# A change to a kernel

A Trainium2 kernel in raw Bass. Each change is traced through the code before it is run; then its result is given, and at the end why.

## The inputs

From the reference program:

~~~python
D_MODEL = 1024
BATCH = 1
SEQ = 128
DEPTH = 1
DEC_BATCH = 1
DEC_SEQ = 256
PAST_LEN = 128
GRID_W = 64
D_CONV = D_MODEL
D_RNN = D_MODEL
N_RNN_HEADS = 8
RNN_HEAD_DIM = D_RNN // N_RNN_HEADS
CONV_MIX_W = 3
CONV_MIX_LEFT = 1
RNN_CONV_W = 4
RNN_CONV_LEFT = 2
RG_C = 8.0
N_GROUPS = 4
EXPERTS_PER_GROUP = 8
N_EXPERTS = N_GROUPS * EXPERTS_PER_GROUP
TOP_K = 2
D_EXPERT = 512
EPS = 1e-6
D_IN = 3 * D_CONV + 2 * D_RNN + 2 * D_MODEL
IN_SPLITS = (D_CONV, 2 * D_CONV, 3 * D_CONV, 3 * D_CONV + D_RNN, 3 * D_CONV + 2 * D_RNN,
             3 * D_CONV + 2 * D_RNN + D_MODEL)
F32 = jnp.float32
kernel_name = 'hybrid_conv_rglru_hmoe_diffusion_step'
~~~

The reference program's inputs, by name, type and shape:

~~~text
x_prompt: float32 [1, 128, 1024]
x_sample: float32 [1, 256, 1024]
state_rnn: float32 [1, 1, 2, 1024]
c: float32 [1, 1024]
c_ctx: float32 [1024]
w_ada: float32 [1, 1024, 6144]
b_ada: float32 [1, 6144]
g_norm1: float32 [1, 1024]
g_norm2: float32 [1, 1024]
w_in: float32 [1, 1024, 7168]
conv_w: float32 [1, 3, 1024]
w_conv_out: float32 [1, 1024, 1024]
rnn_conv_w: float32 [1, 4, 1024]
rnn_conv_b: float32 [1, 1024]
w_gate_a: float32 [1, 2, 8, 128, 128]
b_gate_a: float32 [1, 2, 1024]
w_gate_x: float32 [1, 2, 8, 128, 128]
b_gate_x: float32 [1, 2, 1024]
lam: float32 [1, 2, 1024]
w_rnn_out: float32 [1, 1024, 1024]
w_o: float32 [1, 1024, 1024]
w_router_group: float32 [1, 1024, 4]
b_router_group: float32 [1, 4]
w_router_expert: float32 [1, 1024, 32]
b_router_expert: float32 [1, 32]
w1: float32 [1, 32, 1024, 512]
w3: float32 [1, 32, 1024, 512]
w2: float32 [1, 32, 512, 1024]
g_final: float32 [1024]
~~~

## The kernel

This version passes the check below. Parts that the changes do not touch are left out, as marked.

~~~python
from contextlib import ExitStack
import concourse.bass as bass
from concourse import mybir
F32 = mybir.dt.float32
F32R = mybir.dt.float32r
U32 = mybir.dt.uint32
I32 = mybir.dt.int32
ALU = mybir.AluOpType
ACT = mybir.ActivationFunctionType
AX_X = mybir.AxisListType.X
P = 128
EPS = 1e-6
RG_C = 8.0
GRID_W = 64
def layer_program(nc, x_prompt, x_sample, state_rnn, c, c_ctx, w_ada, b_ada, g_norm1, g_norm2, w_in,
# ... lines 16 to 18 left out
    D = w_o.shape[1]
# ... lines 20 to 24 left out
    NG = w_router_group.shape[2]
    NE = w_router_expert.shape[2]
    EG = NE // NG
    FE = w1.shape[3]
    JF = FE // P
    assert NP_TOK == P and D == 1024 and FE == 512 and NS_TOK % GRID_W == 0
    CW = 512
# ... lines 32 to 37 left out
    BANKS = 8
# ... lines 39 to 43 left out
    CAP = 64
    OB = 4
    OC = (T - CAP) // OB
# ... lines 47 to 51 left out
    CVW, RCW, RCB, BGA, BGX, LAM, NPAR = 96, 120, 152, 160, 176, 192, 208
    NPA = 96
# ... lines 54 to 117 left out
    with ExitStack() as ctx:
        def sb(name, shape, dt=F32):
            return ctx.enter_context(nc.sbuf_tensor(name, shape, dt))
        def sem(name):
            return ctx.enter_context(nc.semaphore(name))
        CHUNK = 4 * KD * CW
        HALF = P // 2
        assert CAP == HALF
        TROWS = 80
        XW, ZW = KD * HALF, JF * HALF
# ... lines 128 to 144 left out
        x_T = over("x_T", "ra", [P, KD, HALF])
        zT_buf = over("zT_buf", "ra", [P, ZW], offset=4 * XW)
# ... lines 147 to 160 left out
        ident = sb("ident", [P, P])
        ones = sb("ones", [P, P])
        before = sb("before", [P, P])
# ... lines 164 to 188 left out
        weight_col = sb("weight_col", [CAP, 4])
# ... lines 190 to 193 left out
        bank = [ctx.enter_context(nc.psum_tensor(f"bank{i}", [P, 512], F32)) for i in range(BANKS)]
# ... lines 195 to 199 left out
        both = oh[:, 2 * n_oh:2 * n_oh + TT * NE].rearrange("p (t e) -> p t e", t=TT)
# ... lines 201 to 245 left out
        sil = lru[0:CAP, D + 3 * CW:D + 3 * CW + FE]
        z_rows = xcy[:, 2 * D:2 * D + FE]
        z = z_rows[0:CAP, :].rearrange("t (j p) -> t p j", j=JF)
# ... lines 249 to 251 left out
        oz = slot5[:, 0:JF * OT].rearrange("p (j t) -> p j t", j=JF)
        osil = slot5[:, JF * OT:JF * OT + OT]
# ... lines 254 to 328 left out
        xT_a = sem("x_blocks_by_scalar")
# ... lines 330 to 332 left out
        z_ready = sem("z_ready")
        zT_done = sem("z_transposed")
        zT_in = sem("zT_copied")
# ... lines 336 to 379 left out
        def quarter(q):
            n, m = SPLIT[q // CT], q % CT
            return slot_k(n)[:, :, m * P:(m + 1) * P], \
                subs[:, q % SUBS].rearrange("p x (k n) -> p x k n", k=KD)
        def wait_sub_free(eng, q):
            if q >= SUBS:
                wait_quarter_used(eng, q - SUBS)
        def wait_quarter_used(eng, q):
            kind, half = chunks[SPLIT[q // CT]]
            wait_tile(eng, (kind, CT * half + q % CT))
        def wait_split(eng, q):
            if q < SUBS:
                eng.wait_ge(first_lo, q + 1)
            else:
                eng.wait_ge(lo_p, q - SUBS + 1)
        def write_lo(eng, q, done):
            src, pair = quarter(q)
            eng.wait_ge(hi_ready, q + 1)
            eng.tensor_tensor(pair[:, 1], src, pair[:, 0].bitcast(F32), ALU.subtract).then_inc(done, 1)
        def wait_chunk(eng, n):
            eng.wait_ge(landed[n % SLOTS], 16 * (n // SLOTS + 1))
        def wait_chunk_used(eng, n):
            if chunks[n][0] == "ada":
                wait_tile(eng, ("adaR", chunks[n][1]))
            elif n < NSPLIT:
                if SPLIT.index(n) == 0:
                    wait_split(eng, SUBS - 1)
                wait_split(eng, 4 * SPLIT.index(n) + 3)
            else:
                wait_tile(eng, ("wo", TT - 1, chunks[n][1]))
        def chunk_src(kind, half):
            if kind == "ada":
                return ada_v[:, :, CW * half:CW * (half + 1)]
            if kind in U_COL:
                a = U_COL[kind] + CW * half
                return win_v[:, :, a:a + CW]
            src = {"ya": wco_v, "yb": wro_v, "wo": wo_v}[kind]
            return src[:, :, CW * half:CW * (half + 1)]
        def slot_k(n):
            return ring[:, n % SLOTS, :].rearrange("p (k n) -> p k n", k=KD)
        SPREAD = (3, 5, 7)
        FIRST_T = (4, 5)
        moe_slots = [ring[:, 0, :], ring[:, 1, :], slot5[:, :], slot7[:, :], slot6[:, :], ring[:, 2, :], ring[:, 3, :],
# ... lines 423 to 428 stand in the diff
        def wait_weights(eng, i, s, w):
            n = moe_slot(s, w)
            before_moe = N1 // SLOTS if n in IN_RING else 0
            eng.wait_ge(moe_landed[n], 16 * (i * (3 * LAP // MSLOTS) + (3 * s + w) // MSLOTS + 1 + before_moe))
        @block.sync
        def _(eng):
            def rows_of(dst, src, sem_):
                eng.dma_start(dst, src).then_inc(sem_, 16)
            eng.dma_start(x_in_rows[:, 0, :], x_prompt[0]).then_inc(x_in, 16)
            eng.dma_start(x_in_rows[:, 1:TT, :], x_sample[0].rearrange("(t p) d -> p t d", p=P)).then_inc(x_in, 16)
            b = par_rows[:, 1, :]
            o = CVW
            for src in (conv_w[0], rnn_conv_w[0]):
                n = src.shape[0] * KD
                rows_of(b[o - CVW:o - CVW + n, :], src.rearrange("w (r p) -> (w r) p", p=P), params_in[1])
                o += n
            rows_of(b[RCB - CVW:RCB - CVW + KD, :], rnn_conv_b[0].rearrange("(r p) -> r p", p=P), params_in[1])
            for at, src in ((BGA, b_gate_a), (BGX, b_gate_x), (LAM, lam)):
                rows_of(b[at - CVW:at - CVW + 2 * KD, :], src[0].rearrange("d (r p) -> (d r) p", p=P),
                        params_in[1])
            for n, (kind, half) in enumerate(chunks):
                if n == 12:
                    rows_of(wr[:, :, 0:NG], w_router_group[0].rearrange("(k p) n -> p k n", p=P), router_in)
                    rows_of(wr[:, :, NG:], w_router_expert[0].rearrange("(k p) n -> p k n", p=P), router_in)
                    rows_of(br[:, 0:NG], b_router_group[0].partition_broadcast(P), bias_in)
                    rows_of(br[:, NG:], b_router_expert[0].partition_broadcast(P), bias_in)
                if n == 6:
                    for x, src in enumerate((w_gate_a, w_gate_x)):
                        for d in range(2):
                            eng.dma_start(gw[:, x, d, :, :], src[0, d].rearrange("h i j -> i h j"))\
                                .then_inc(gate_w_in, 16)
                if n >= SLOTS:
                    wait_chunk_used(eng, n - SLOTS)
                eng.dma_start(slot_k(n), chunk_src(kind, half)).then_inc(landed[n % SLOTS], 16)
            wait_tile(eng, ("yb", KD - 1))
            eng.wait_ge(mod_out, 16)
            def load_mod(v, dst):
                eng.dma_start(dst, mod_rows_v[:, v, :].partition_broadcast(P)).then_inc(mod_in[v], 16)
            load_mod(0, G1)
            load_mod(2, A2)
            load_mod(1, B2)
            def load(e, s, w):
                n = moe_slot(s, w)
# ... lines 472 to 522 left out
            with eng.If(most > CAP):
                with eng.Fori(0, NE) as e:
# ... lines 525 to 527 left out
                    eng.dma_start(ring[:, 2, :].rearrange("p (j n) -> p j n", j=JF),
# ... lines 529 to 537 left out
        def _(eng):
            eng.memset(ident[:, :], 0.0).then_inc(consts, 1)
            eng.memset(ones[:, :], 1.0).then_inc(consts, 1)
            eng.wait_ge(consts, 2)
            eng.affine_select(out=ident[:, :], in_=ident[:, :], compare_op=ALU.not_equal, fill=1.0,
# ... lines 543 to 558 left out
            def weight_column(e, s):
                eng.tensor_copy(weight_col[:, s:s + 1], slot_weight[:, bass.ds(e, 1)]).then_inc(weight_cols, 1)
# ... lines 561 to 567 left out
            def times_gain(t, half):
                cols = slice(half * CW, (half + 1) * CW)
# ... lines 570 to 574 left out
            def token_rows(t):
# ... lines 576 to 578 left out
                eng.tensor_scalar(r[:, 50:52], r[:, 46:48], float(NE // 2), float(CAP - 1), ALU.is_ge, ALU.mult)
                then(eng.tensor_scalar(r[:, 52:54], r[:, 52:54], -1.0, None, ALU.add))
                for k in range(2):
                    eng.tensor_scalar(rank_oh[:, t, k, :, :], iota[:, 0:CAP].unsqueeze(1).to_broadcast([P, 2, CAP]),
                                      r[:, 52 + k:53 + k], r[:, 50 + k:51 + k], ALU.mult, ALU.add)
                for k in range(2):
                    last = eng.tensor_scalar(tok_oh[:, t, k, :], pick[:, t, k, :], tok[:, k, t:t + 1], None,
                                             ALU.mult)
                last.then_inc(places_ready, 1)
            steps = [0]
            def then(ins):
                ins.then_inc(step_p, 1)
                steps[0] += 1
                eng.wait_ge(step_p, steps[0])
            wait_read(eng, ("yb", KD - 1))
            eng.wait_ge(mod_in[2], 16)
            times_gain(0, 0)
            times_gain(0, 1)
            times_gain(1, 0)
            token_rows(0)
            times_gain(1, 1)
            times_gain(2, 0)
            token_rows(1)
            times_gain(2, 1)
            token_rows(2)
            wait_read(eng, ("list",))
            eng.wait_ge(flag_ready, 1)
            for t in range(TT):
                eng.wait_ge(h2_out[t], 16)
            token_column(0, 0)
            eng.wait_ge(xg_used, 1)
            gather(1, 1)
            token_column(1, 1)
            eng.wait_ge(slot_weights, 1)
            for e in range(2):
                weight_column(e, e)
            for e in range(2, 4):
                eng.wait_ge(xg_used, e - 1)
                gather(e, e % 2)
                token_column(e, e)
                weight_column(e, e)
            with eng.Fori(1, NE // 4) as i:
# ... lines 621 to 627 stand in the diff
            most = eng.value_load(flag[0:1, 0:1], min_val=0, max_val=T)
            with eng.If(most > CAP):
                eng.wait_ge(o_list, 1)
                with eng.Fori(0, NE) as e:
                    eng.wait_ge(o_end, e + 1)
                    for b in range(OB):
                        eng.tensor_copy(oidx[b][:, :], olist[:, b, bass.ds(e, 1)]).then_inc(o_idx, 1)
                    eng.wait_ge(o_idx, e * OB + OB)
                    eng.sem_inc(gathers_begun, 1)
                    for b in range(OB):
                        eng.indirect_dma_start(
                            out=oxg[0:OC, b, :], out_offset=None, in_=h2_dram[:, :],
                            in_offset=bass.IndirectOffsetOnAxis(ap=oidx[b][:, 0:1], axis=0),
                            bounds_check=T - 1, oob_is_err=False,
                        ).then_inc(o_xg_in, 16)
                eng.wait_ge(o_yout, 16 * NE * OB)
                eng.wait_ge(o_slots, 1)
                for t in range(TT):
                    for k in range(2):
                        eng.indirect_dma_start(
                            out=yg[:, t, k, :], out_offset=None, in_=oy_dram[:, :],
                            in_offset=bass.IndirectOffsetOnAxis(ap=oslot_u[:, t, k:k + 1], axis=0),
                        ).then_inc(o_yg_in[t], 16)
                eng.wait_ge(o_added, TT)
        @block.tensor
        def _(eng):
            def open_tile(name):
                n = N_OF[name]
                if n >= BANKS:
                    eng.wait_ge(bank_free[n % BANKS], n // BANKS)
                return bank[n % BANKS]
            def transpose_params(j):
                rows = (NPA, NPAR - NPA)[j]
                ps = open_tile(("par", j))
                eng.wait_ge(params_in[j], 16 * (7 if j == 0 else 6))
                eng.transpose(ps[:, 0:rows], par_rows[0:rows, j, :], ident[0:rows, 0:rows])\
                    .then_inc(tile_done, 1)
            def transpose_x(k):
                ps = open_tile(("xT", k))
                eng.wait_ge(xs_ready, TT)
                for t in range(TT):
                    mm = eng.transpose(ps[:, t * P:(t + 1) * P], xs[:, t, k * P:(k + 1) * P], ident[:, :])
# ... lines 670 to 679 left out
            def ada_columns(j):
                ps = open_tile(("adaC", j))
                rows = arow[:, j, :] if j < 4 else arow_late
                eng.wait_ge(selectors, 1)
                wait_read(eng, ("adaR", j))
                for m in range(CT):
                    mm = eng.matmul(ps[:, 2 * m:2 * m + 2], rows[:, m * P:(m + 1) * P], selc[:, :],
                                    start=True, stop=True)
                mm.then_inc(tile_done, 1)
            def transpose_mod():
# ... lines 690 to 693 left out
                eng.transpose(ps[0:2 * 4 * KD, 0:P], mod2[:, :, :, :].rearrange("p c v k -> p (c v k)"), ident[:, :])\
# ... lines 695 to 746 left out
            def constants(b, n):
                for _ in range(n):
                    eng.matmul(bank[b][:, 0:T], ones[:, :], iota[:, :], start=True, stop=True)
# ... lines 750 to 782 left out
            eng.transpose(ps[0:16, 0:P], stc[:, :], ident[:, :]).then_inc(tile_done, 1)
# ... lines 784 to 796 left out
            def transpose_x1(t, half):
                ps = open_tile(("x1T", t, half))
                eng.wait_ge(x1_ready, 2 * t + half + 1)
                for m in range(4):
                    k = 4 * half + m
                    mm = eng.transpose(ps[:, m * P:(m + 1) * P], x_rows[:, t, k * P:(k + 1) * P], ident[:, :])
# ... lines 803 to 812 left out
            def first_rows(t):
                ps = bank[N_OF[("x0",)] % BANKS]
# ... lines 815 to 818 left out
                for half in range(2):
                    mm = eng.matmul(ps[half * HALF:(half + 1) * HALF, :], sel[:, t, :], h2[:, t % 2, half * CW:(half + 1) * CW],
# ... lines 821 to 835 left out
            def list_tokens(ts):
                ps = bank[N_OF[("list",)] % BANKS]
# ... lines 838 to 847 left out
            def out_with_transposes(t, half, *blocks):
                out_rows(t, half, [("x1T", *b) for b in blocks])
# ... lines 850 to 865 left out
            wait_read(eng, ("rank", 1))
            rank_bank = N_OF[("rank", 1)] % BANKS
            constants(rank_bank, 2)
            rank_tokens(2)
            count_tokens()
            first_rows(2)
            constants(rank_bank, 1)
            def banks_read(which):
                for b in which:
                    uses = (len(stream) - b + BANKS - 1) // BANKS
                    eng.wait_ge(bank_free[b], uses)
            def transpose_rows(e, s, land):
                if land is not None:
                    eng.wait_ge(xg_in[s], land)
                else:
                    eng.wait_ge(x0_copied, 1)
                    banks_read((*FIRST_T, N_OF[("x0",)] % BANKS))
                into = (0, 1) if land is not None else FIRST_T
                rows = xg[:, s, :].rearrange("t (p k) -> t k p", k=KD)
                for k in range(KD):
                    b, m = k // 4, k % 4
                    mm = eng.transpose(bank[into[b]][:, m * P:m * P + TROWS], rows[0:TROWS, k, :], ident[0:TROWS, 0:TROWS])
                mm.then_inc(xg_used, 1)
            def sum_weights():
                eng.wait_ge(weights_ready, TT)
                for t in range(TT):
                    for k in range(2):
                        mm = eng.matmul(bank[7][0:CAP, 0:NE], rank_oh[:, t, k, 0, :], pick[:, t, k, :],
                                        start=(t == 0 and k == 0), stop=(t == TT - 1 and k == 1))
                mm.then_inc(weights_done, 1)
            def spread(i, s, e, bs):
                eng.wait_ge(y_lo_done, e + 1)
                eng.wait_ge(onehot_ready, e + 1)
                for b in bs:
                    t, half = b // 2, b % 2
                    if not (isinstance(i, int) and i == 0 and s == 0 and b < 3):
                        eng.wait_ge(gated, e * 6 + (b - 2))
                    elif b == 2:
                        eng.wait_ge(slot_weights, 1)
                    eng.matmul(bank[SPREAD[b % 3]][:, :], token_oh[s % 2][:, t * P:(t + 1) * P], y_hl[:, half, :],
                               start=True, stop=True).then_inc(spread_done, 1)
            def hidden(i, s, e, first, between, last):
# ... lines 908 to 914 stand in the diff
                else:
                    wait_weights(eng, i, s, 0)
                    wait_weights(eng, i, s, 1)
                w1_k, w3_k = (moe_slots[moe_slot(s, w)].rearrange("p (k n) -> p k n", k=KD) for w in range(2))
                ps = bank[2]
                for k in range(KD):
                    if k == 3:
                        between()
                    if last and k == KD // 2:
                        wait_weights(eng, i, s, 0)
                        wait_weights(eng, i, s, 1)
                    eng.matmul(ps[HALF:P, :], x_T[:, k, :], w1_k[:, k, :], start=(k == 0), stop=(k == KD - 1))
# ... lines 927 to 950 stand in the diff
                def spread_before(bs):
                    if not first:
                        spread(i if s else i - 1, (s - 1) % LAP, e - 1, bs)
                hidden(i, s, e, first, (lambda: list_tokens(range(2, 3))) if first else (lambda: spread_before(range(3))), last)
                if first:
                    banks_read(range(BANKS))
                    sum_weights()
                    constants(rank_bank, 2)
# ... lines 959 to 965 stand in the diff
            banks_read((2,))
            transpose_rows(0, 1, None)
            for s in range(LAP):
                expert(0, s)
            with eng.Fori(1, NE // LAP - 1) as i:
                for s in range(LAP):
                    expert(i, s)
            for s in range(LAP):
                expert(NE // LAP - 1, s, last=(s == LAP - 1))
            eng.wait_ge(last_y_ready, 1)
            eng.wait_ge(onehot_ready, NE)
# ... lines 977 to 983 stand in the diff
                rows = slice(half * HALF, (half + 1) * HALF)
                eng.matmul(bank[LAST_SPREAD[b]][:, :], picked[rows, t * P:(t + 1) * P], last_y[rows, :],
                           start=True, stop=True).then_inc(spread_done, 1)
            eng.wait_ge(flag_ready, 1)
            most = eng.value_load(flag[0:1, 0:1], min_val=0, max_val=T)
            with eng.If(most > CAP):
                eng.wait_ge(added, 6 * NE)
                for b in range(OB):
                    for t in range(TT):
                        for k in range(2):
                            eng.wait_ge(o_onehot, (b * TT + t) * 2 + k + 1)
                            mm = eng.matmul(bank[0][0:OC, b * NE:(b + 1) * NE],
                                            orank[:, b * OC:(b + 1) * OC], tok_oh[:, t, k, :],
                                            start=(t == 0 and k == 0), stop=(t == TT - 1 and k == 1))
                            mm.then_inc(o_table, 1)
                eng.wait_ge(o_list, 1)
                with eng.Fori(0, NE) as e:
                    eng.wait_ge(o_xg_in, e * (16 * OB) + 16 * OB)
                    for b in range(OB):
                        rows = oxg[0:OC, b, :].rearrange("t (p k) -> t k p", k=KD)
                        eng.wait_ge(o_xgT, e * (2 * OB) + 2 * b + 1)
                        for k in range(KD):
                            mm = eng.transpose(bank[k // 4][:, (k % 4) * OC:(k % 4 + 1) * OC],
                                               rows[:, k, :], ident[0:OC, 0:OC])
                        mm.then_inc(o_trans, 1)
                    eng.wait_ge(o_xgT, e * (2 * OB) + 2 * OB + 1)
                    eng.wait_ge(o_landed[0], e * 16 + 16)
                    eng.wait_ge(o_landed[1], e * 16 + 16)
                    for j in range(JF):
                        eng.wait_ge(o_z, e * JF + j + 1)
                        for m in range(2):
                            w = ring[:, m, :].rearrange("p (k n) -> p k n", k=KD)
                            for k in range(KD):
                                mm = eng.matmul(bank[2 + m][:, 0:OT], w[:, k, j * P:(j + 1) * P],
                                                oxgT[:, k, :], start=(k == 0), stop=(k == KD - 1))
                            mm.then_inc(o_prod, 1)
                    eng.wait_ge(o_z, e * JF + JF + 1)
                    eng.wait_ge(o_landed[2], e * 16 + 16)
                    w = ring[:, 2, :].rearrange("p (j n) -> p j n", j=JF)
                    for b in range(OB):
                        eng.wait_ge(o_y, e * (2 * OB) + 2 * b + 1)
                        for half in range(2):
                            for j in range(JF):
                                mm = eng.matmul(bank[4 + half][0:OC, :], oz[:, j, b * OC:(b + 1) * OC],
                                                w[:, j, half * 512:(half + 1) * 512],
                                                start=(j == 0), stop=(j == JF - 1))
                        mm.then_inc(o_down, 1)
        @block.scalar
        def _(eng):
# ... lines 1033 to 1037 left out
            def tile(name):
                n = N_OF[name]
                eng.wait_ge(tile_done, n + 1)
                return bank[n % BANKS], bank_free[n % BANKS]
            fed = [0]
            def feed(last_q):
                while fed[0] <= min(last_q, NQ - 1):
# ... lines 1045 to 1049 left out
                    eng.activation(pair[:, 0], src, ACT.Copy).then_inc(hi_ready, 1)
                    fed[0] += 1
            def ada_copy(j):
# ... lines 1053 to 1060 left out
                eng.activation(dst, ps[:, :], ACT.Copy).then_inc(free, 1)
# ... lines 1062 to 1087 left out
            for name, number in START[2:]:
                if name == "xT":
                    ps, free = tile(("xT", number))
                    eng.activation(xTr[:, number, :], ps[:, 0:T], ACT.Copy).then_inc(free, 1)
                elif name == "adaR":
                    ada_copy(number)
            for k in range(KD):
                eng.wait_ge(h_whole, k + 1)
                eng.activation(h_hl[:, 0, k, :], xTr[:, k, :], ACT.Copy).then_inc(act_hi, 1)
# ... lines 1097 to 1099 left out
            def copy_xr(h):
# ... lines 1101 to 1103 left out
                eng.activation(xrp[:, h % 2, 2:2 + NP_TOK], ps[:, 0:NP_TOK], ACT.Copy)
                eng.activation(xrp[:, h % 2, 2 + S0:2 + TG], ps[:, NP_TOK:T], ACT.Copy)\
# ... lines 1106 to 1138 left out
            def copy_c(half):
                for m in range(CT):
# ... lines 1141 to 1143 left out
                    eng.activation(cpad[:, m, 1:1 + NP_TOK], ps[:, 0:NP_TOK], ACT.Copy)
                    eng.activation(cpad[:, m, 2 + NP_TOK:].rearrange("p (r q) -> p r q", r=ROWS)[:, :, 0:GRID_W],
                                   ps[:, NP_TOK:T].rearrange("p (r q) -> p r q", r=ROWS), ACT.Copy)\
# ... lines 1147 to 1202 left out
            for kind, dst in (("ma", SA), ("mb", SB)):
                for k in range(KD):
# ... lines 1205 to 1209 left out
                    if kind == "mb":
                        eng.wait_ge(hg_ready, KD)
                        eng.activation(hs_hl[:, 0, k, :], hs[:, k, :], ACT.Copy).then_inc(act_hi, 1)
# ... lines 1213 to 1215 left out
            for k in range(KD):
                feed_behind("yb", k)
                if k == CT - 1:
                    ps, free = tile(("modT",))
                    eng.activation(mod_rows, ps[0:2 * 4 * KD, 0:P], ACT.Copy).then_inc(free, 1)
                    wait_read(eng, ("modT",))
                    eng.dma_start(mod_dram[:, :], mod_rows).then_inc(mod_out, 16)
                if k == 2:
                    for kk in range(KD):
                        wait_read(eng, ("b", kk))
                        eng.activation(h_hl[:, 0, kk, :], ya_in[:, kk, :], ACT.Copy).then_inc(act_hi, 1)
# ... lines 1227 to 1230 left out
            eng.activation(st_sb, ps[0:16, 0:P], ACT.Copy).then_inc(free, 1)
# ... lines 1232 to 1234 left out
            def x1_copy(t, half):
# ... lines 1236 to 1238 left out
                eng.activation(x1T[:, 4 * half:4 * half + 4, :].rearrange("p k t -> p (k t)"),
                               ps[:, :], ACT.Copy).then_inc(free, 1)
            def square(t):
                eng.wait_ge(x1_ready, 2 * t + 2)
                eng.activation(row_junk[:, :], x_rows[:, t, :], ACT.Square, accum_out=stat[:, 1, 0, t:t + 1])\
                    .then_inc(ssq_ready, 1)
            def root(t):
                eng.wait_ge(mean_ready, t + 2)
                eng.activation(stat[:, 1, 2, t:t + 1], stat[:, 1, 1, t:t + 1], ACT.Sqrt)\
                    .then_inc(rms_ready, 1)
            def store(t):
                eng.wait_ge(h2_ready, t + 1)
                eng.dma_start(h2_dram[t * P:(t + 1) * P, :], h2[:, t % 2, :]).then_inc(h2_out[t], 16)
            def top_exps(t):
                eng.wait_ge(tops_ready, t + 1)
                eng.activation(rt[:, t, 0:NG], lg[:, t, 0:NG], ACT.Exp, bias=rt[:, t, 32:33],
                               accum_out=rt[:, t, 33:34])
                eng.activation(rt[:, t, 34:35], rt[:, t, 35:36], ACT.Exp).then_inc(texp_ready, 1)
            square(0)
            root(0)
            x1_copy(0, 0)
            x1_copy(0, 1)
            square(1)
            root(1)
            store(0)
            x1_copy(1, 0)
            x1_copy(1, 1)
            store(1)
            x1_copy(2, 0)
            square(2)
            x1_copy(2, 1)
            root(2)
            store(2)
            ps, _ = tile(("x0",))
            eng.wait_ge(h2_out[1], 16)
            eng.activation(xg[0:CAP, 1, 0:CW], ps[0:HALF, :], ACT.Copy).then_inc(x0_copied, 1)
            eng.wait_ge(xg_used, 1)
            eng.activation(x_T[:, 0:4, :], bank[FIRST_T[0]][:, :].rearrange("p (m t) -> p m t", m=4)[:, :, 0:HALF], ACT.Copy)\
                .then_inc(xT_a, 1)
            for t in range(TT):
                top_exps(t)
            def rows_copy(e):
                eng.wait_ge(xg_used, e + 1)
# ... lines 1282 to 1291 stand in the diff
                    eng.wait_ge(spread_done, e * 6)
                for half in range(2):
                    rows = slice(half * HALF, (half + 1) * HALF)
                    eng.activation(y_hl[rows, half, :], bank[4][rows, :], ACT.Copy).then_inc(y_hi_done, 1)
            def expert(i, s, last=False):
# ... lines 1297 to 1303 stand in the diff
                    rows_copy(e + 1)
                zT_copy(e)
                if not last:
                    y_hi(i, s, e)
                if first:
                    rows_copy(1)
            for s in range(LAP):
                expert(0, s)
            with eng.Fori(1, NE // LAP - 1) as i:
                for s in range(LAP):
                    expert(i, s)
            for s in range(LAP):
                expert(NE // LAP - 1, s, last=(s == LAP - 1))
            eng.wait_ge(flag_ready, 1)
            most = eng.value_load(flag[0:1, 0:1], min_val=0, max_val=T)
            with eng.If(most > CAP):
                with eng.Fori(0, NE) as e:
                    for b in range(OB):
                        eng.wait_ge(o_trans, e * OB + b + 1)
                        eng.activation(oxgT[:, 0:4, b * OC:(b + 1) * OC],
                                       bank[0][:, 0:4 * OC].rearrange("p (k t) -> p k t", k=4),
                                       ACT.Copy).then_inc(o_xgT, 1)
                    for j in range(JF):
                        eng.wait_ge(o_prod, e * (2 * JF) + 2 * j + 1)
                        eng.wait_ge(o_z, e * JF + j + 1)
                        eng.activation(osil, bank[2][:, 0:OT], ACT.Silu).then_inc(o_silu, 1)
                    for b in range(OB):
                        eng.wait_ge(o_down, e * OB + b + 1)
                        eng.activation(oy[0:OC, 0:512], bank[4][0:OC, :], ACT.Copy).then_inc(o_y, 1)
                        eng.wait_ge(o_y, e * (2 * OB) + 2 * b + 3)
                        eng.dma_start(oy_rows[e, b * OC:(b + 1) * OC, :], oy[0:OC, :]).then_inc(o_yout, 16)
                        eng.wait_ge(o_yout, e * (16 * OB) + 16 * b + 16)
                    eng.sem_inc(o_end, 1)
                eng.wait_ge(o_added, TT)
            eng.activation(stat[:, 1, 2, 0:1], stat[:, 1, 1, 0:1], ACT.Sqrt)
            for t in range(TT):
                eng.wait_ge(added, 6 * (NE - 1) + 2 * t + 2)
                if t:
                    eng.wait_ge(ssq_ready, 2 * TT + t)
                eng.activation(o_junk, x_rows[:, t, :], ACT.Square, accum_out=stat[:, 2, 0, t:t + 1])\
                    .then_inc(ssq_ready, 1)
                eng.wait_ge(mean_ready, TT + t + 2)
                eng.activation(stat[:, 2, 2, t:t + 1], stat[:, 2, 1, t:t + 1], ACT.Sqrt)\
# ... lines 1347 to 1349 left out
        def _(eng):
# ... lines 1351 to 1355 left out
            def tile(name):
                n = N_OF[name]
                eng.wait_ge(tile_done, n + 1)
                return bank[n % BANKS], bank_free[n % BANKS]
# ... lines 1360 to 1371 left out
            mean_square(0, slice(0, TT))
# ... lines 1373 to 1381 left out
            eng.reduce_sum(selc[:, :], ident[:, :].rearrange("p (g r) -> p r g", g=4)[:, 0:2, :], AX_X)\
                .then_inc(selectors, 1)
            def ada_columns(j):
                ps, free = tile(("adaC", j))
                bias = pT[:, BADA + CT * j:BADA + CT * (j + 1)]
                for cnd in range(2):
# ... lines 1388 to 1391 left out
                    last = eng.tensor_tensor(
                        dst, ps[:, 0:2 * CT].rearrange("p (m c) -> p m c", c=2)[:, :, cnd], bias, ALU.add)
                last.then_inc(free, 1)
# ... lines 1395 to 1405 left out
            for cnd in range(2):
                last = eng.scalar_tensor_tensor(out=A1[:, :, cnd], in0=mod[:, KD:2 * KD, cnd], scalar=1.0,
                                                in1=pT[:, GN1:GN1 + KD], op0=ALU.add, op1=ALU.mult)
            then(last)
# ... lines 1410 to 1413 left out
            for k in range(KD + 1):
                if k < KD:
                    wait_read(eng, ("xT", k))
                    for cnd, (a, b) in enumerate(((0, NP_TOK), (NP_TOK, T))):
                        last = eng.tensor_scalar(xTr[:, k, a:b], xTr[:, k, a:b], A1[:, k, cnd:cnd + 1],
                                                 mod[:, k, cnd:cnd + 1], ALU.mult, ALU.add)
                    last.then_inc(h_whole, 1)
# ... lines 1421 to 1467 left out
            def scans(b):
# ... lines 1469 to 1473 left out
                for hh in range(2):
# ... lines 1475 to 1477 left out
                    last = eng.tensor_tensor_scan(r_b[:, 1, hh, ::-1], a_b[:, 1, hh, ::-1],
                                                  i_b[:, 1, hh, ::-1], pT[:, STB + h:STB + h + 1],
                                                  ALU.mult, ALU.add)
                then(last)
# ... lines 1482 to 1570 left out
            def router_constants():
                ps, free = tile(("rc",))
                eng.wait_ge(bias_in, 32)
                for cnd in range(2):
                    last = eng.tensor_tensor(rc[:, cnd, :], ps[:, 64 * cnd:64 * cnd + NG + NE], br[:, :], ALU.add)
                last.then_inc(free, 1)
# ... lines 1577 to 1592 left out
            def residual(t, half):
                cnd = 0 if t == 0 else 1
                cols = slice(half * CW, (half + 1) * CW)
# ... lines 1596 to 1601 left out
            def mean(t):
                eng.wait_ge(ssq_ready, TT + t + 1)
                mean_square(1, slice(t, t + 1))
# ... lines 1605 to 1616 left out
            def choose(t):
# ... lines 1618 to 1636 left out
                for k in range(2):
                    last = eng.tensor_scalar(pick[:, t, k, :], iota[:, 0:NE], r[:, 46 + k:47 + k], None,
                                             ALU.is_equal)
                then(last)
# ... lines 1641 to 1645 left out
            def weights(t):
# ... lines 1647 to 1652 left out
                for k in range(2):
                    last = eng.tensor_scalar(pick[:, t, k, :], pick[:, t, k, :], wts[:, t, k:k + 1], None, ALU.mult)
                last.then_inc(weights_ready, 1)
            def place(t):
# ... lines 1657 to 1660 left out
                if t == TT - 1:
                    ps0, free0 = tile(("x0",))
                    eng.wait_ge(h2_out[1], 16)
                    eng.tensor_copy(xg[0:CAP, 1, CW:D], ps0[HALF:P, :]).then_inc(free0, 1)
                    eng.wait_ge(xg_used, 1)
                    eng.tensor_copy(x_T[:, 4:8, :], bank[FIRST_T[1]][:, :].rearrange("p (m t) -> p m t", m=4)[:, :, 0:HALF])\
# ... lines 1667 to 1674 left out
                for k in range(2):
                    last = eng.tensor_scalar(rank_oh[:, t, k, :, :], rank_oh[:, t, k, :, :], rank[:, t, k:k + 1],
                                             None, ALU.is_equal)
                last.then_inc(onehots_ready, 1)
# ... lines 1679 to 1709 left out
            eng.tensor_scalar(lists[:, :], ps[0:CAP, 0:NE], float(UNUSED), None, ALU.add).then_inc(free, 1)
            def rows_copy(e):
                eng.wait_ge(xg_used, e + 1)
                eng.tensor_copy(x_T[:, 4:8, :], bank[1][:, :].rearrange("p (m t) -> p m t", m=4)[:, :, 0:HALF])\
                    .then_inc(xT_v, 1)
            def token_onehot(e, s):
                eng.wait_ge(token_cols, e + 1)
                if not (isinstance(e, int) and e < 2):
                    eng.wait_ge(spread_done, e * 6 - 6)
                eng.tensor_scalar(token_oh[s % 2][:, :], iota[:, :], token_col[:, s % 4:s % 4 + 1], None, ALU.is_equal)\
                    .then_inc(onehot_ready, 1)
            def y_lo(e):
                for half in range(2):
                    rows, others = (slice(h * HALF, (h + 1) * HALF) for h in (half, 1 - half))
                    eng.wait_ge(y_hi_done, e * 2 + half + 1)
                    last = eng.tensor_tensor(y_hl[others, half, :], bank[4][rows, :], y_hl[rows, half, :].bitcast(F32),
                                             ALU.subtract)
                last.then_inc(y_lo_done, 1)
            def add_spread(i, s, e, bs):
                def gate(b):
                    t, half = b // 2, b % 2
                    eng.wait_ge(spread_done, e * 6 + b + 1)
                    if not (isinstance(i, int) and i == 0 and s == 0 and b < 3):
                        eng.wait_ge(added, e * 6 + (b - 2))
                    eng.tensor_tensor(y_gated[:, b % 3, :], bank[SPREAD[b % 3]][:, :],
                                      G2[:, 0 if t == 0 else 1, half * CW:(half + 1) * CW], ALU.mult).then_inc(gated, 1)
                def add(b):
                    t, half = b // 2, b % 2
                    eng.wait_ge(gated, e * 6 + b + 1)
                    if not (isinstance(i, int) and i == 0 and s == 0):
                        eng.wait_ge(added, e * 6 + (b - 5))
                    rows = x_rows[:, t, half * CW:(half + 1) * CW]
                    eng.tensor_tensor(rows, rows, y_gated[:, b % 3, :], ALU.add).then_inc(added, 1)
                for b in bs:
                    gate(b)
                for b in bs:
                    add(b)
            def expert(i, s, last=False):
                e = i * LAP + s
                first = isinstance(i, int) and i == 0 and s == 0
                if not first:
                    add_spread(i if s else i - 1, (s - 1) % LAP, e - 1, range(3))
# ... lines 1752 to 1762 stand in the diff
                    add_spread(i if s else i - 1, (s - 1) % LAP, e - 1, range(3, 6))
                token_onehot(e, s)
                if not last:
                    y_lo(e)
                if first:
                    rows_copy(1)
            def gain_of_last():
                eng.wait_ge(xg_used, NE)
                eng.tensor_scalar(late[:, 0:1], slot_token[:, NE - 1:NE], float(P), None, ALU.is_lt)
                then(eng.tensor_scalar(late[:, 1:2], slot_token[:, NE - 1:NE], float(P), None, ALU.is_ge))
                for half in range(2):
                    rows, cols = slice(half * HALF, (half + 1) * HALF), slice(half * CW, (half + 1) * CW)
                    then(eng.tensor_scalar(last_gain[rows, :], G2[rows, 0, cols], late[rows, 0:1], None, ALU.mult))
                    then(eng.scalar_tensor_tensor(out=last_gain[rows, :], in0=G2[rows, 1, cols], scalar=late[rows, 1:2],
                                                  in1=last_gain[rows, :], op0=ALU.mult, op1=ALU.add))
            for t in range(TT):
                weights(t)
            eng.wait_ge(weights_done, 1)
            eng.tensor_copy(slot_weight[:, :], bank[7][0:CAP, 0:NE]).then_inc(slot_weights, 1)
            eng.wait_ge(mod_in[3], 16)
            for s in range(LAP):
                expert(0, s)
            with eng.Fori(1, NE // LAP - 1) as i:
                for s in range(LAP):
                    expert(i, s)
            for s in range(LAP - 1):
                expert(NE // LAP - 1, s)
            gain_of_last()
            expert(NE // LAP - 1, LAP - 1, last=True)
            eng.wait_ge(flag_ready, 1)
            most = eng.value_load(flag[0:1, 0:1], min_val=0, max_val=T)
            eng.wait_ge(y_done, NE)
            eng.tensor_tensor(last_y, bank[4][:, :], last_gain, ALU.mult).then_inc(last_y_ready, 1)
            def add_last(b):
                t, half = b // 2, b % 2
                eng.wait_ge(spread_done, 6 * (NE - 1) + b + 1)
                eng.wait_ge(added, 6 * (NE - 2) + b + 1)
                rows = x_rows[:, t, half * CW:(half + 1) * CW]
                eng.tensor_tensor(rows, rows, bank[LAST_SPREAD[b]][:, :], ALU.add).then_inc(added, 1)
            for b in range(6):
                add_last(b)
            eng.wait_ge(gfin_in, 16)
# ... lines 1805 to 1810 left out
            with eng.If(most > CAP):
# ... lines 1812 to 1822 left out
                eng.tensor_scalar(olist_f, bank[0][0:OC, 0:OB * NE], float(UNUSED), None, ALU.add).then_inc(o_list, 1)
# ... lines 1824 to 1828 left out
                with eng.Fori(0, NE) as e:
                    for b in range(OB):
                        eng.wait_ge(o_xgT, e * (2 * OB) + 2 * b + 2)
                        eng.tensor_copy(oxgT[:, 4:8, b * OC:(b + 1) * OC],
                                        bank[1][:, 0:4 * OC].rearrange("p (k t) -> p k t", k=4))\
                            .then_inc(o_xgT, 1)
                    for j in range(JF):
                        eng.wait_ge(o_silu, e * JF + j + 1)
                        eng.wait_ge(o_prod, e * (2 * JF) + 2 * j + 2)
                        eng.tensor_tensor(oz[:, j, :], bank[3][:, 0:OT], osil, ALU.mult).then_inc(o_z, 1)
                    for b in range(OB):
                        eng.wait_ge(o_y, e * (2 * OB) + 2 * b + 2)
                        eng.tensor_copy(oy[0:OC, 512:D], bank[5][0:OC, :]).then_inc(o_y, 1)
# ... lines 1842 to 1860 left out
            def last_mean(t):
                eng.wait_ge(ssq_ready, 2 * TT + t + 1)
                mean_square(2, slice(t, t + 1))
# ... lines 1864 to 1897 left out
~~~

## The check

Each version is built for the chip and then run in the instruction-level simulator with its race detector on. The run must end, and the outputs must be finite and agree with the reference within bounds. A version can fail by a data race, a semaphore race, a deadlock, NaN or inf, wrong values, a read of memory that it has not written, or a refusal by the build. The simulator fills memory that was never written with NaN and refuses most reads of bytes that still belong to an earlier tile.

## Change 1, to the kernel above

~~~diff
--- before.py
+++ after.py
@@ -423,6 +423,7 @@
                      gate_w[:, :]]
         moe_landed = [landed[0], landed[1], landed[4], landed[7], landed[6], landed[2], landed[3], landed[5]]
         IN_RING = (0, 1, 5, 6)
+        ZT_BANK = (6, 0)
         assert NE % LAP == 0 and 3 * LAP % MSLOTS == 0
         def moe_slot(s, w):
             return (3 * s + w) % MSLOTS
@@ -621,7 +622,7 @@
                 for s in range(4):
                     eng.wait_ge(xg_used, i * 4 + (s - 1))
                     gather(i * 4 + s, s % 2)
-                    eng.wait_ge(z_ready, i * 4 + (s - 3))
+                    eng.wait_ge(z_ready, i * 8 + 2 * (s - 3))
                     token_column(i * 4 + s, s)
                     weight_column(i * 4 + s, s)
             eng.wait_ge(flag_ready, 1)
@@ -908,7 +909,7 @@
                 eng.wait_ge(xT_a, e + 1)
                 eng.wait_ge(xT_v, e + 1)
                 if not first:
-                    eng.wait_ge(z_ready, e)
+                    eng.wait_ge(z_ready, e * 2)
                 if last:
                     eng.wait_ge(half_landed[0], 16)
                     eng.wait_ge(half_landed[1], 16)
@@ -927,24 +928,30 @@
                     mm = eng.matmul(ps[0:HALF, :], x_T[:, k, :], w3_k[:, k, :], start=(k == 0), stop=(k == KD - 1))
                 mm.then_inc(h13_done, 1)
             def z_times(i, s, e, first):
-                eng.wait_ge(zT_in, e + 1)
+                eng.wait_ge(zT_in, e * 2 + 1)
                 if not first:
                     eng.wait_ge(y_lo_done, e)
                 wait_weights(eng, i, s, 2)
                 w = moe_slots[moe_slot(s, 2)].rearrange("p (j n) -> p j n", j=JF)
                 ps = bank[4]
                 for j in range(JF):
+                    if j == JF // 2:
+                        eng.wait_ge(zT_in, e * 2 + 2)
                     eng.matmul(ps[0:HALF, :], zT_buf[:, j * HALF:(j + 1) * HALF], w[:, j, 0:CW],
                                start=(j == 0), stop=(j == JF - 1))
                     mm = eng.matmul(ps[HALF:P, :], zT_buf[:, j * HALF:(j + 1) * HALF], w[:, j, CW:D],
                                     start=(j == 0), stop=(j == JF - 1))
                 mm.then_inc(y_done, 1)
-            def transpose_z(e):
-                eng.wait_ge(z_ready, e + 1)
+            def transpose_z(e, rows_in_bank):
                 rows = z_rows.rearrange("t (j p) -> t j p", j=JF)
-                for j in range(JF):
-                    mm = eng.transpose(bank[6][:, j * P:j * P + TROWS], rows[0:TROWS, j, :], ident[0:TROWS, 0:TROWS])
-                mm.then_inc(zT_done, 1)
+                for h in range(2):
+                    if h and rows_in_bank:
+                        eng.wait_ge(xT_a, e + 2)
+                    eng.wait_ge(z_ready, e * 2 + h + 1)
+                    for m in range(JF // 2):
+                        mm = eng.transpose(bank[ZT_BANK[h]][:, m * P:m * P + TROWS], rows[0:TROWS, h * JF // 2 + m, :],
+                                           ident[0:TROWS, 0:TROWS])
+                    mm.then_inc(zT_done, 1)
             def expert(i, s, last=False):
                 e = i * LAP + s
                 first = isinstance(i, int) and i == 0 and s == 0
@@ -959,7 +966,7 @@
                 if not last and not first:
                     transpose_rows(e + 1, 1 - s % 2, 16 * (i * (LAP // 2) + (s + 1) // 2 + (1 - s % 2)))
                 spread_before(range(3, 6))
-                transpose_z(e)
+                transpose_z(e, not last and not first)
                 z_times(i, s, e, first)
                 if first:
                     transpose_rows(1, 1, 16)
@@ -977,7 +984,7 @@
             eng.wait_ge(gated, 6 * (NE - 1))
             eng.wait_ge(xT_a, NE)
             eng.wait_ge(xT_v, NE)
-            eng.wait_ge(z_ready, NE)
+            eng.wait_ge(z_ready, 2 * NE)
             picked = token_oh[(LAP - 1) % 2][:, :].bitcast(F32)
             for b in range(6):
                 t, half = b // 2, b % 2
@@ -1282,10 +1289,12 @@
                 eng.activation(x_T[:, 0:4, :], bank[0][:, :].rearrange("p (m t) -> p m t", m=4)[:, :, 0:HALF], ACT.Copy)\
                     .then_inc(xT_a, 1)
             def zT_copy(e):
-                eng.wait_ge(zT_done, e + 1)
-                eng.activation(zT_buf[:, :].rearrange("p (j t) -> p j t", j=JF),
-                               bank[6][:, :].rearrange("p (j t) -> p j t", j=JF)[:, :, 0:HALF], ACT.Copy)\
-                    .then_inc(zT_in, 1)
+                for h in range(2):
+                    blocks = slice(h * JF // 2, (h + 1) * JF // 2)
+                    eng.wait_ge(zT_done, e * 2 + h + 1)
+                    eng.activation(zT_buf[:, :].rearrange("p (j t) -> p j t", j=JF)[:, blocks, :],
+                                   bank[ZT_BANK[h]][:, :].rearrange("p (j t) -> p j t", j=JF)[:, 0:JF // 2, 0:HALF], ACT.Copy)\
+                        .then_inc(zT_in, 1)
             def y_hi(i, s, e):
                 eng.wait_ge(y_done, e + 1)
                 if not (isinstance(i, int) and i == 0 and s == 0):
@@ -1297,7 +1306,7 @@
                 e = i * LAP + s
                 eng.wait_ge(h13_done, e + 1)
                 if not (isinstance(i, int) and i == 0 and s == 0):
-                    eng.wait_ge(z_ready, e)
+                    eng.wait_ge(z_ready, e * 2)
                 eng.activation(sil, bank[2][HALF:P, :], ACT.Silu).then_inc(silu_done, 1)
                 first = isinstance(i, int) and i == 0 and s == 0
                 if not last and not first:
@@ -1752,11 +1761,14 @@
                 eng.wait_ge(silu_done, e + 1)
                 eng.wait_ge(weight_cols, e + 1)
                 if not first:
-                    eng.wait_ge(zT_done, e)
-                eng.scalar_tensor_tensor(out=z, in0=bank[2][0:HALF, :].rearrange("t (p j) -> t p j", j=JF),
-                                         scalar=weight_col[:, s % 4:s % 4 + 1],
-                                         in1=sil.rearrange("t (p j) -> t p j", j=JF),
-                                         op0=ALU.mult, op1=ALU.mult).then_inc(z_ready, 1)
+                    eng.wait_ge(zT_done, e * 2)
+                for j in (0, JF // 2):
+                    blocks = slice(j, j + JF // 2)
+                    eng.scalar_tensor_tensor(out=z[:, :, blocks],
+                                             in0=bank[2][0:HALF, :].rearrange("t (p j) -> t p j", j=JF)[:, :, blocks],
+                                             scalar=weight_col[:, s % 4:s % 4 + 1],
+                                             in1=sil.rearrange("t (p j) -> t p j", j=JF)[:, :, blocks],
+                                             op0=ALU.mult, op1=ALU.mult).then_inc(z_ready, 1)
                 if not last and not first:
                     rows_copy(e + 1)
                 if not first:
~~~

### Trace

**Step 1. The diff, hunk by hunk.**
- `ZT_BANK = (6, 0)`: a new Python constant naming two PSUM banks.
- GpSimd loop: the `z_ready` target goes from `i * 4 + (s - 3)` to `i * 8 + 2 * (s - 3)`; it guards the `weight_col` slots.
- `hidden`: the `z_ready` target becomes `e * 2`; it guards bank 2.
- `z_times`: `zT_in` is awaited at `e * 2 + 1`, then at `e * 2 + 2` when `j == 2`; reads `zT_buf`, writes bank 4.
- `transpose_z`: two halves of two blocks, into banks 6 and 0, a `z_ready` wait each, one `zT_done` each, and an `xT_a` wait before the second.
- Tensor tail: `z_ready` target `2 * NE`.
- `zT_copy`: two ScalarE copies, two `zT_in`.
- Scalar `expert`: `z_ready` target `e * 2`, guarding `sil`.
- Vector `expert`: `zT_done` target `e * 2`; two `scalar_tensor_tensor`, two `z_ready`.

**Step 2. Indices and shapes.** JF = 512/128 = 4. `slice(h * JF // 2, (h + 1) * JF // 2)` parses left to right: h=0 gives 0:2, h=1 gives 2:4. In `transpose_z`, `h * JF // 2 + m` gives blocks 0,1 then 2,3. The destinations `m * P:m * P + TROWS` are columns 0:80 and 128:208 of each bank. `zT_copy` reads `[:, 0:JF // 2, 0:HALF]`, columns 0:64 and 128:192, all inside the written ranges, and puts them in `zT_buf` blocks `blocks`. Input [128, 2, 64] matches output [128, 2, 64]. Nothing unwritten is read from either bank.

The vector halves use j in {0,1} and {2,3}. `z` comes from `"t (j p) -> t p j"`, so they write columns 0:256 and 256:512 of `z_rows`; `in0` and `in1` take the same j subset of their `"t (p j)"` view. All three operands are [64, 128, 2]. One tensor input is in PSUM and the other in SBUF, so the PSUM skill page's limit of one PSUM tensor input is kept. The element mapping is that of the removed single instruction.

**Step 3. Semaphore totals.** Each expert now gives two `z_ready`, two `zT_done`, two `zT_in`. After expert e the counts are 2e+2.
- Vector, e=1: `zT_done` 2, both transposes of expert 0. For e=31: 62.
- Scalar, e=1: `z_ready` 2, both reads of `sil` finished before the next Silu writes it.
- `hidden`, e=1: `z_ready` 2, both reads of bank 2 finished.
- GpSimd, i=1, s=0: 8 − 6 = 2. Expert 4 reuses column 0, which expert 0 read; its two products give 2. For s=3: 8, experts 0 to 3 complete, and expert 3 is the former reader of column 3. At the last i (NE/4 − 1 = 7), s=3: 56, experts 0 to 27; expert 31 replaces 27.
- Tail: `2 * NE`.

Could an intermediate count be met by the wrong increment? Each semaphore has one producing engine issuing the halves in order: ScalarE and VectorE are strict FIFO, and TensorE matmuls complete in program order by the Trainium skill's tensor-engine page. An odd count thus means the first half. No old-unit wait on these three names remains in the printed lines; left-out lines, such as those of `load`, cannot be inspected.

**Step 4. Bank 0, the new sharing.** `transpose_rows(e + 1, ...)` writes banks 0 and 1 for a middle expert, and scalar `rows_copy(e + 1)` reads bank 0. Can the second z transpose overwrite those rows before they are copied?

`xT_a` is 1 after the start copy for expert 0, 2 after `rows_copy(1)`, so `rows_copy(e + 1)` brings e+2. The guard is `eng.wait_ge(xT_a, e + 2)`. At e=1 it awaits 3, exactly `rows_copy(2)`; at e=30, 32. That protects the rows.

The opposite direction: at expert e+1, `transpose_rows` writes bank 0 while scalar might still be reading the z half of expert e. TensorE passed `wait_ge(zT_in, e * 2 + 2)` inside `z_times(e)`, so that copy was complete. At e=0 the same wait precedes `transpose_rows(1, 1, 16)`.

**Step 5. First and last experts.** Expert 0 passes `rows_in_bank` False. `banks_read(range(BANKS))` runs after `hidden` and before `transpose_z`, so older readers of bank 0 are finished. `constants(rank_bank, 2)` may write any bank, but it is TensorE work issued earlier, and its results are not read. The first row transposes went to `FIRST_T = (4, 5)`, not 0.

Expert 31 passes False as well: no `rows_copy(32)` exists, so waiting for 33 would have hung; it is skipped. The last bank-0 rows were copied by `rows_copy(31)`, awaited by `hidden` as `xT_a` e+1 = 32. Afterwards `LAST_SPREAD`, whose value is left out, may include 0 or 6; either is safe, because `z_times(31)` already awaited `zT_in` 64 on the same queue.

**Step 6. Deadlock around the new wait.** Middle e: TensorE runs hidden, row transposes, spreads 3 to 5, z half 0, then awaits `xT_a` e+2. Scalar: Silu, `rows_copy(e + 1)` needing `xg_used` e+2, then `zT_copy`. The `xg_used` increment stands before the new wait on TensorE, and scalar does not need `zT_done` before `rows_copy`. Vector issues both products before its row copy and `add_spread(range(3, 6))`; the products need `zT_done` 2e, already issued in expert e−1. Spreads 3 to 5 need `gated` from the earlier `range(3)` group. No cycle appears. Expert 0: scalar copies z halves before `rows_copy(1)`, and TensorE transposes rows 1 after `z_times(0)`; the orders agree.

**Step 7. Overlap newly allowed between halves.** TensorE reads `z_rows` columns 0:256 while vector writes 256:512: disjoint. Scalar writes `zT_buf` columns 128:256 while TensorE reads 0:128 in `z_times`; the j=2 wait guards the rest. Overwriting `zT_buf` for e+1 follows scalar's own `y_done` wait in `y_hi(e)`. TensorE writes bank 0 while scalar reads bank 6: different banks. Vector still reads bank 2 while TensorE is in transposes, and no TensorE write to bank 2 comes before the `e * 2` wait. Bank 4's accumulation pauses for a wait in the middle; other matmuls into that bank do not intervene, and the two partition halves occupy separate quadrants.

The 16 extra rows (64 to 79) read through `TROWS` remain outside what vector writes; their earlier writer is left out, but the range is the one read before. Their output columns 64:80 are never copied.

**Step 8. Weighing.** No printed path reaches a fault. The riskiest new access is the z transpose into bank 0 beside the gathered-row transposes; `eng.wait_ge(xT_a, e + 2)` closes it one way and `eng.wait_ge(zT_in, e * 2 + 2)` the other. What remains is a stale single-unit count in an omitted line, which would most likely show as a race. The forecast is that the version passes.

Verdict before the run: it passes the check (chance of passing: 88 in 100).

### Result

The version passed the check. It also gave the right result on a Trainium2 chip.

## Why change 1 passed

A near version failed with a data race:

~~~text
PsumBankConflict: PSUM bank conflict (core 0): Activation READ(bank6) and the earlier PE WRITE(bank6) both use PSUM bank 6, partitions 0-31, and nothing orders them: the earlier instruction is PE instruction #2110 and engine Activation is only synchronized with PE instructions through #2108.
Prior Instruction I-3329 :  PE Matmult out=[dt.float32@bank6_set+384:[[512, 128], [1, 80]]] in=[dt.float32@ident_set:[[128, 80], [1, 80]], dt.float32@xcy_58_set+2432:[[3096, 80], [1, 128]]] start_tensor_calc=True stop_tensor_calc=True is_transpose=True tile_size=(128, 128) tile_position=(0, 0)  update:S[z_transposed]++1
[cut]
~~~

From that version to this one:

~~~diff
--- before.py
+++ after.py
@@ -424,4 +424,5 @@
         moe_landed = [landed[0], landed[1], landed[4], landed[7], landed[6], landed[2], landed[3], landed[5]]
         IN_RING = (0, 1, 5, 6)
+        ZT_BANK = (6, 0)
         assert NE % LAP == 0 and 3 * LAP % MSLOTS == 0
         def moe_slot(s, w):
@@ -942,10 +943,13 @@
                                     start=(j == 0), stop=(j == JF - 1))
                 mm.then_inc(y_done, 1)
-            def transpose_z(e):
+            def transpose_z(e, rows_in_bank):
                 rows = z_rows.rearrange("t (j p) -> t j p", j=JF)
                 for h in range(2):
+                    if h and rows_in_bank:
+                        eng.wait_ge(xT_a, e + 2)
                     eng.wait_ge(z_ready, e * 2 + h + 1)
-                    for j in range(h * JF // 2, (h + 1) * JF // 2):
-                        mm = eng.transpose(bank[6][:, j * P:j * P + TROWS], rows[0:TROWS, j, :], ident[0:TROWS, 0:TROWS])
+                    for m in range(JF // 2):
+                        mm = eng.transpose(bank[ZT_BANK[h]][:, m * P:m * P + TROWS], rows[0:TROWS, h * JF // 2 + m, :],
+                                           ident[0:TROWS, 0:TROWS])
                     mm.then_inc(zT_done, 1)
             def expert(i, s, last=False):
@@ -963,5 +967,5 @@
                     transpose_rows(e + 1, 1 - s % 2, 16 * (i * (LAP // 2) + (s + 1) // 2 + (1 - s % 2)))
                 spread_before(range(3, 6))
-                transpose_z(e)
+                transpose_z(e, not last and not first)
                 z_times(i, s, e, first)
                 if first:
@@ -1290,5 +1294,5 @@
                     eng.wait_ge(zT_done, e * 2 + h + 1)
                     eng.activation(zT_buf[:, :].rearrange("p (j t) -> p j t", j=JF)[:, blocks, :],
-                                   bank[6][:, :].rearrange("p (j t) -> p j t", j=JF)[:, blocks, 0:HALF], ACT.Copy)\
+                                   bank[ZT_BANK[h]][:, :].rearrange("p (j t) -> p j t", j=JF)[:, 0:JF // 2, 0:HALF], ACT.Copy)\
                         .then_inc(zT_in, 1)
             def y_hi(i, s, e):
~~~

The weakest place is the overlap that the split creates: ScalarE copies the first half of z out of PSUM while TensorE is still transposing the second.

The near version put both halves in `bank[6]`. Its message names a PE write at `bank6_set+384`, which is block j=3 (its source offset 2432 is 2048 + 384), and says that Activation was synchronized only through PE #2108 while the write was #2110. The reader is likely the h=0 `zT_copy`: its wait `zT_done, e * 2 + h + 1` covers blocks 0 and 1 only. Disjoint columns do not help. The Trainium skill's PSUM page states that two engines on one bank and quadrant collide whatever the address, and the message applies that rule to partitions 0-31.

Here `ZT_BANK = (6, 0)` sends the second half to bank 0, so the early reader and the later writer use different banks. Bank 0 also holds the gathered-row transposes. `eng.wait_ge(xT_a, e + 2)` holds the second half until `rows_copy(e + 1)` has read them. In the other direction, `eng.wait_ge(zT_in, e * 2 + 2)` in `z_times` precedes the next row transposes on TensorE's queue. The next first half in bank 6 follows that same wait.

The trace in hindsight. The forecast was right. Step 7 decided it: "TensorE writes bank 0 while scalar reads bank 6: different banks" is the very pair that failed in the near version. Step 4 closed bank 0 both ways: at e=1 the guard awaits 3, the count after `rows_copy(2)`, and at e=30 it awaits 32. Step 8 ranked the bank 0 sharing as riskiest, which the near run neither confirms nor contradicts; dropping that guard is not run.

Step 3's doubt about hidden old-unit waits and step 5's about `LAST_SPREAD` rested on left-out lines; the pass shows no fault from either in the simulator, and the reported chip run gave the right result.

To carry over. When a PSUM hand-off between two engines is split so that one reads the first part while the other writes the second, check that the parts lie in different banks (or at least different quadrants), not only in different columns, and that a bank taken over is guarded both ways against its other user.
